# A change to a kernel

A Trainium2 kernel in raw Bass. Each change is traced through the code before it is run; then its result is given, and at the end why.

## The inputs

From the reference program:

~~~python
D_MODEL = 1024
BATCH = 1
SEQ = 512
DEPTH = 2
N_EVEN = (DEPTH + 1) // 2
N_ODD = DEPTH // 2
GLA_HEADS = 4
GLA_DK = 64
GLA_DV = 128
GLA_GATE_RANK = 16
GLA_GATE_TAU = 16.0
GLA_CHUNK = 64
DSA_HEADS = 4
DSA_HEAD_DIM = 128
IDX_HEADS = 8
IDX_DIM = 64
DSA_TOPK = 256
POOL_WINDOWS = (2, 4, 8, 16)
POOL_GROUPS = 4
POOL_CH = 128
SB_HEADS = 4
SB_HEAD_DIM = 128
BLOCK_Q = 128
ROPE_THETA = 10000.0
NORM_EPS = 1e-6
D_FF = ((8 * D_MODEL + 3 * 256 - 1) // (3 * 256)) * 256
AB_SPLITS = (GLA_HEADS * GLA_DK, GLA_HEADS * GLA_DK, GLA_HEADS * GLA_DV, GLA_GATE_RANK,
             GLA_HEADS * GLA_DV,
             DSA_HEADS * DSA_HEAD_DIM, DSA_HEADS * DSA_HEAD_DIM, DSA_HEADS * DSA_HEAD_DIM,
             IDX_HEADS * IDX_DIM, IDX_DIM, IDX_HEADS)
AB_IN = sum(AB_SPLITS)
D_MIX_AB = GLA_HEADS * GLA_DV + DSA_HEADS * DSA_HEAD_DIM
CD_SPLITS = (POOL_GROUPS * POOL_CH, SB_HEADS * SB_HEAD_DIM, SB_HEADS * SB_HEAD_DIM,
             SB_HEADS * SB_HEAD_DIM)
def setup_inputs(seed=0):
    out = dict(first_inputs(seed))
    for name, value in second_inputs(seed + 1).items():
        if name != "x":
            out[name + "_2"] = value
    for name, value in third_inputs(seed + 2).items():
        if name != "x":
            out[name + "_3"] = value
    return out
def setup_inputs(seed=0):
    import zlib
    import numpy as np
    out = dict(_drawn_inputs(seed))
    spreads = {}
    factors = {'gla_gate_b': 8.0,
     'dsa_q_norm': 3.217,
     'dsa_k_norm': 3.867,
     'ctx_3': 8.0,
     'c_ctx_3': 8.0,
     'b_mod_3': 8.0,
     'g_pre_mix_3': 7.602,
     'g_post_mix_3': 7.729,
     'g_pre_mlp_3': 7.663,
     'g_post_mlp_3': 8.0,
     'ret_decay_logit_3': 8.0,
     'sgu_w_s_3': 3.231,
     'sgu_b_s_3': 8.0,
     'sgu_norm_3': 8.0,
     'w_branch_a_3': 3.412,
     'w_branch_b_3': 3.709}
    for name, (base, spread) in spreads.items():
        noise = np.random.default_rng([zlib.crc32(name.encode()), seed]).standard_normal(out[name].shape)
        drawn = base * np.exp(spread * noise) if base else spread * noise
        out[name] = __import__('jax').numpy.asarray(drawn.astype(out[name].dtype))
    for name, factor in factors.items():
        out[name] = (out[name] * factor).astype(out[name].dtype)
    return out
~~~

## The kernel

This version passes the check below. Parts that the changes do not touch are left out, as marked.

~~~python
from contextlib import ExitStack, contextmanager
import numpy as np
import concourse.bass as bass
from concourse import mybir
F32 = mybir.dt.float32
F32R = mybir.dt.float32r
I32 = mybir.dt.int32
ALU = mybir.AluOpType
ACT = mybir.ActivationFunctionType
AX = mybir.AxisListType
P = 128
S = 512
D = 1024
KD = D // P
# ... lines 15 to 24 left out
RING = 4
SLOT = 8 * P
ADA_RING = 4
POOL = 58
SPLIT_RING = 2
ACT_ROWS = 8
TRIG = (12, 13, 10, 11)
FIRST_ROWS = (0, 2, 4, 6, 8, 14, 16, 18, 20, 22, 24, 26, 28, 34, 36, 38)
# ... lines 33 to 83 left out
def late_constants():
# ... lines 85 to 89 left out
    cols = np.tile(np.arange(64, dtype=np.float32), S // 64)
    freqs = (np.float32(10000.0) ** (-np.arange(32, dtype=np.float32) / 32)).astype(np.float32)
    ang = np.concatenate([rows[:, None] * freqs, cols[:, None] * freqs], axis=-1).astype(np.float64).T
# ... lines 93 to 105 left out
VECTORS = [
    ("mix_norm", 2 * D), ("ffn_norm", 2 * D), ("ada_b", 2 * 6 * D), ("gla_gate_b", 256), ("gla_out_norm", P),
    ("dsa_q_norm", P), ("dsa_k_norm", P), ("pool_scale", 4 * P), ("sb_q_norm", P), ("sb_k_norm", P),
    ("norm_mix_2", 2 * D), ("norm_ffn_2", 2 * D), ("norm_final_2", D), ("m_conv_w_2", 4 * D), ("m_conv_b_2", D),
    ("m_head_norm_2", D), ("c_b_in_2", 2 * D), ("c_dw_w_2", CONV * D), ("c_dw_b_2", D), ("c_ln_g_2", D),
    ("c_ln_b_2", D), ("c_b_out_2", D), ("f_conv_w_2", 2 * 3 * 2 * FF), ("f_conv_b_2", 2 * 2 * FF),
    ("b_mod_3", 6 * D), ("g_pre_mix_3", D), ("g_post_mix_3", D), ("g_pre_mlp_3", D), ("g_post_mlp_3", D),
# ... lines 113 to 118 left out
STAGES = [
    ("iq", "feat", 4, 8), ("ik", "feat", 1, 8), ("dv", "tok", 4, 8), ("gv", "tok", 4, 8), ("gq", "feat", 2, 8),
# ... lines 121 to 148 left out
def projection_keys():
    keys = []
    for name, kind, tiles, _ in STAGES:
        keys += [(name, t) for t in range(tiles)]
        if name == "ik":
            keys += [("iw", t) for t in range(NB)] + [("glow", 0)]
        if name == "mqk":
# ... lines 156 to 162 stand in the diff
    for t in range(1, 10):
        k += [("stat_d", t - 1)] if t <= 8 else []
        k += [("rot_d", t - 2)] if t >= 2 else []
    k += [("kdt", t) for t in range(2)] + [("att", h) for h in range(4)]
    units = [(b, h) for b in range(NB) for h in range(4)]
# ... lines 168 to 172 left out
    k += [("ss", 1), ("bc", 1), ("ss", 2), ("bc", 2)]
    k += [("stat_s", t) for t in range(8)] + [("z", 0, j) for j in range(NB)]
    for slot in range(SB_SLOTS):
# ... lines 176 to 180 left out
    k += [("ss", 3), ("bc", 3), ("ss", 4), ("bc", 4)]
    k += [("acol", 0)]
    for slot in range(10):
# ... lines 184 to 190 left out
    k += [("ss", 5), ("bc", 5), ("ss", 6), ("bc", 6), ("ssc", 0), *(("dw", t) for t in range(KD)), ("lnm", 0), ("lnv", 0), ("ss", 7), ("bc", 7)]
    k += [("ss", 8), ("ss", 9), ("bc", 9), ("bc", 8)]
# ... lines 193 to 198 left out
    k += [("ssy", 0), ("ss", 10), ("bc", 10), ("ssy", 1)]
# ... lines 200 to 226 left out
class Ring:
    def __init__(self, banks, full, empty, keys):
        self.banks, self.full_sem, self.empty_sem = banks, full, empty
        self.number = {key: n for n, key in enumerate(keys)}
# ... lines 231 to 236 left out
    def filled(self, key):
        return self.full_sem, self.number[key] + 1
    def emptied(self, key):
        n = self.number[key]
        return self.empty_sem[n % RING], n // RING + 1
class Chip:
    def __init__(self, nc, ctx, dram):
        self.dram = dram
        def sb(name, shape, dt=F32):
            return ctx.enter_context(nc.sbuf_tensor(name, shape, dt))
        def sem(name):
            return ctx.enter_context(nc.semaphore(name))
# ... lines 249 to 252 left out
        with ExitStack() as rows:
            self.ada = rows.enter_context(nc.sbuf_tensor("ada_ring", [P, (ADA_RING - 1) * D], F32))
            self.cond = rows.enter_context(nc.sbuf_tensor("cond", [P, 2 * D], F32))
        self.late_r = sb("late_rounded", [P, (ADA_RING + 1) * D], F32R)
        self.sq_const = sb("squares", [P, len(SQUARES) * P])
        self.other = sb("others", [P, sum(v.shape[1] for v in other_constants().values())])
        self.vec = sb("vectors", [P, NV])
# ... lines 260 to 263 left out
        self.mod = sb("mod", [P, 4 * 48])
        self.gain = sb("gain", [P, 9 * 8])
        self.acc = sb("ada_acc", [P, 8])
        self.small = sb("small", [P, 208])
# ... lines 268 to 276 left out
        with ExitStack() as mlstm:
            mlstm.enter_context(nc.sbuf_tensor("below_m_lo", [P, (KD + 36) * S], F32))
# ... lines 279 to 285 left out
        self.sgu_w = self.cond[:, 3 * S:4 * S]
        self.sgu_b = self.cond[:, 2 * S:3 * S]
        banks = [ctx.enter_context(nc.psum_tensor(n, [P, RING, S], F32)) for n in ("proj_banks", "mix_banks")]
        self.proj = Ring(banks[0], sem("proj_full"), [sem(f"proj_empty{i}") for i in range(RING)], projection_keys())
        self.mix = Ring(banks[1], sem("mix_full"), [sem(f"mix_empty{i}") for i in range(RING)], mixing_keys())
        self.landed = [sem(f"w_landed{i}") for i in range(RING)]
        self.first_rows = [sem(f"first_row{i}") for i in range(len(FIRST_ROWS))]
        self.ada_landed = [sem(f"ada_landed{i}") for i in range(ADA_RING)]
# ... lines 294 to 300 stand in the diff
            "p_head", "hm_ready", "hsq_ready", "den_abs", "u_ready", "u_centred", "u_sq", "u_normed", "u_act",
            "x_ready", "r_normed", "ctx_sq", "ctx_scaled", "hc_ready", "final_sq", "final_summed", "final_sum", "vs_var", "vs_std", "vs_ready", "lg_abs", "lg_ready", "table_arg", "table_ready",
            "pr_ready", "sgu_ready", "merged", "relu_ready", "mlp_raw", "mlp_hi", "mlp_mid", "y_sq", "y_summed", "out_ready", "out_stored",
        )}
        self.first_chunk, n = {}, 0
        self.first_split, m = {}, 0
        for s in STAGES:
            self.first_chunk[s[0]] = n
# ... lines 309 to 312 left out
    def T(self, i, n=1):
        return self.pool[:, i * S:(i + n) * S]
    def X(self, k):
        return self.x[:, k * S:(k + 1) * S]
    def H(self, k):
        return self.h[:, k * S:(k + 1) * S]
    def ada_slot(self, row):
        q = row % ADA_RING
        if q < ADA_RING - 1:
            return self.ada[:, q * D:(q + 1) * D]
        return self.cond[:, D:2 * D] if row < 80 else self.T(56, 2)
    def ada_has_landed(self, row):
        return self.ada_landed[row % ADA_RING], 16 * (row // ADA_RING + 1)
    def last_mid(self, n, raw=None, rows=None):
        raw, rows = raw or self.relu_raw, rows or self.ada
# ... lines 328 to 332 left out
    def late_tile(self, i):
        src = self.ada if i < 4 else self.cond
        return src[:, (i % 4) * S:(i % 4 + 1) * S]
# ... lines 336 to 357 left out
    def ctx(self, k):
        return self.ada[:, k * CTX:(k + 1) * CTX]
    def q_scale(self, h):
        return self.small[:, 192 + NB * h:192 + NB * (h + 1)]
    def k_scale(self, h):
        return self.small[:, 176 + NB * h:176 + NB * (h + 1)]
    def ctx_square(self, k):
        return self.cond[:, k * CTX:(k + 1) * CTX]
# ... lines 366 to 369 left out
    def m_limit(self, h):
        return self.cond[:, (h % 2) * S:(h % 2 + 1) * S]
    def m_floor(self, h):
        return self.cond[:, (2 + h % 2) * S:(3 + h % 2) * S]
# ... lines 374 to 390 left out
    def const(self, name):
        at = 0
        for k, v in other_constants().items():
            if k == name:
                return self.other[:, at:at + v.shape[1]]
            at += v.shape[1]
        raise KeyError(name)
    def v(self, name, k=0, n=1):
        return self.vec[:, VCOL[name] + k:VCOL[name] + k + n]
    def m(self, layer, part, k=0, n=1):
        at = 48 * layer + 8 * part + k
        return self.mod[:, at:at + n]
    def g(self, use, k=0, n=1):
        return self.gain[:, 8 * use + k:8 * use + k + n]
    def slot(self, chunk):
        i = chunk % RING
        return self.w[:, i * SLOT:(i + 1) * SLOT]
# ... lines 408 to 415 left out
    def link(self, ins):
        self.done(ins, self.chain)
    def done(self, ins, sem):
        ins.then_inc(sem, 1)
        self.eng.wait_ge(sem, self.next(sem))
# ... lines 421 to 425 left out
MODULATED = {0: (0, 0, 0, 1), 1: (1, 0, 3, 2), 2: (2, 1, 0, 3), 3: (3, 1, 3, 4), 9: (4, 2, 0, 6), 10: (5, 2, 3, 7)}
NORM_OF = {stage: r for r, stage in NORM_AFTER.items()}
PLAIN = {4: ("norm_mix_2", 0), 5: ("norm_ffn_2", 0), 6: ("norm_mix_2", 8), 7: ("norm_ffn_2", 8)}
PLAIN_SPLIT = (4, 5, 7)
SQ0, RSTD = 44, 54
def stat_count(norm):
    return norm if norm < 9 else norm - 1
def h_count(norm, k):
# ... lines 434 to 444 stand in the diff
    for stage in STAGES:
        name, kind, tiles, kt = stage
        first, total = c.first_chunk[name], chunks_of(stage)
        if kt == FT:
            split = c.first_split[name]
            with sp.Fori(0, 2) as i:
                for q in range(12):
                    sp.wait_ge(s["w_split"], i * 12 + (split + q - RING + 1))
                    w = pieces(kt)[q % 3] * P
                    src = d["w_" + name][bass.ds(i * 4 + q // 3, 1)].rearrange("o p f -> p (o f)")[:, (q % 3) * SLOT:(q % 3) * SLOT + w]
                    sp.dma_start(c.slot(first + q)[:, 0:w], src).then_inc(c.landed[(first + q) % RING], 16)
            continue
        looped = kind in ("loop", "branch")
# ... lines 458 to 465 stand in the diff
            use0 = proj.number[(name, 0)]
            with sp.Fori(1, total // RING) as i:
                for q in range(RING):
                    if kind == "branch":
                        if q < 3:
                            sp.wait_ge(s["w_split"], 3 * (i - 1) + (c.first_split[name] + q + 1))
                        else:
                            sp.wait_ge(proj.full_sem, 6 * (i - 1) + (use0 + 6))
                    elif name in SPLIT:
                        sp.wait_ge(s["w_split"], RING * (i - 1) + (c.first_split[name] + q + 1))
                    else:
                        sp.wait_ge(proj.full_sem, use0 + (RING // per) * (i - 1) + q // per + 1)
                    sp.dma_start(c.slot(first + q), d["w_" + name][bass.ds(i * RING + q, 1)].rearrange("o p f -> p (o f)")) \
                        .then_inc(c.landed[(first + q) % RING], 16)
    for k in range(KD):
        sp.wait_ge(s["out_ready"], k + 1)
        sp.dma_start(d["out"][k * P:(k + 1) * P, :], c.X(k)).then_inc(s["out_stored"], 16)
    sp.wait_ge(s["out_stored"], 16 * KD)
def chunk_use(c, chunk):
    name = [s[0] for s in STAGES if c.first_chunk[s[0]] <= chunk][-1]
    if name in SPLIT and (name != "br" or (chunk - c.first_chunk[name]) % 4 < 3):
        n = chunk - c.first_chunk[name]
        return c.sem["w_split"], c.first_split[name] + (n if name != "br" else 3 * (n // 4) + n % 4) + 1
    _, kind, tiles, kt = STAGE[name]
    n = chunk - c.first_chunk[name]
# ... lines 491 to 498 left out
def gpsimd_program(nc, pool, c):
    d, s = c.dram, c.sem
    row = lambda ap: ap.partition_broadcast(P)
    pool.dma_start(c.cond[:, 0:D], row(d["c"])).then_inc(s["c_loaded"], 16)
    for dst, src in (
        (c.T(31).bitcast(I32), row(d["positions"])),
        (c.wsmall[:, :], d["w_small"]), (c.gate_up[:, :], d["gla_gate_up"]), (c.m_bias[:, :], d["m_bias"]),
    ):
        pool.dma_start(dst, src).then_inc(s["setup"], 16)
    def modulation(first, count):
        dram = first + len(FIRST_ROWS)
        for q in range(ADA_RING):
            if first > 0:
                pool.wait_ge(s["ada_used"], first + q - ADA_RING + 1)
            pool.dma_start(c.ada_slot(first + q), d["ada"][dram + q]).then_inc(c.ada_landed[q], 16)
        with pool.Fori(1, count // ADA_RING) as i:
            for q in range(ADA_RING):
# ... lines 516 to 523 stand in the diff
    ):
        pool.dma_start(dst, src).then_inc(s["late"], 16)
    pool.wait_ge(s["gla_ready"], 2)
    modulation(32, 48)
    pool.wait_ge(*c.proj.filled(("up0", 2 * FT - 1)))
    pool.dma_start(c.pool_w, d["pool_w"]).then_inc(s["pool_loaded"], 16)
    pool.wait_ge(s["ada_used"], 80)
    pool.dma_start(c.cond[:, 0:D], row(d["c_3"])).then_inc(s["cond_loaded"], 16)
    pool.dma_start(c.cond[:, D:2 * D], row(d["c_ctx_3"])).then_inc(s["cond_loaded"], 16)
    modulation(80, 48)
    pool.wait_ge(s["m_lo_ready"], KD)
    pool.dma_start(c.ada[:, 0:KD * CTX].rearrange("p (k t) -> p k t", k=KD), d["ctx"].rearrange("(k p) t -> p k t", p=P)).then_inc(s["ctx_loaded"], 16)
    pool.wait_ge(*c.proj.filled(("dn2", 7)))
    for t in range(KD):
        for n, k in enumerate(range(CONV - PE_TAPS[t], CONV)):
# ... lines 539 to 542 left out
    pool.wait_ge(*c.mix.filled(("ss", 9)))
# ... lines 544 to 548 left out
def tensor_program(nc, pe, c):
    s, proj, mix, T, H = c.sem, c.proj, c.mix, c.T, c.H
    mm = nc.tensor.matmul
    def open_bank(ring, key):
        pe.wait_ge(*ring.may_fill(key))
        return ring.bank(key)
    def feature_tile(name, t, rhs, n=S, ready=None):
        bank = open_bank(proj, (name, t))
        per = pieces(STAGE[name][3])
        k = 0
        for q, size in enumerate(per):
            chunk = c.first_chunk[name] + t * len(per) + q
            pe.wait_ge(*c.chunk_landed(chunk))
            for i in range(size):
                if ready is not None:
                    pe.wait_ge(*ready(k))
                last = mm(bank[:, 0:n], c.slot(chunk)[:, i * P:(i + 1) * P], rhs(k), start=k == 0, stop=k == sum(per) - 1)
                k += 1
        last.then_inc(proj.full_sem, 1)
    def first_pair(name, r, lo):
        split0 = c.first_split[name]
        keep_clock(open_bank(proj, (name, 0)))
        for k in range(KD):
            pe.wait_ge(s["h_rounded"], 8 * SPLIT_NORMS.index(r) + k + 1)
            w = slice(k * P, (k + 1) * P)
# ... lines 574 to 579 left out
        for t in range(2):
            for k in range(KD):
                pe.wait_ge(s["h_ready"], h_count(r, k))
                last = mm(proj.bank((name, t)), c.hi(split0 + t)[:, k * P:(k + 1) * P], lo(k), start=False, stop=k == KD - 1)
            last.then_inc(proj.full_sem, 1)
    def pair_step(name, k, hi, lo, first=0):
        split0, w = c.first_split[name], slice(k * P, (k + 1) * P)
        for t in range(2):
            bank = open_bank(proj, (name, t)) if k == first else proj.bank((name, t))
            if k == first:
# ... lines 590 to 594 left out
    def split_loop(name, hi, lo, ready, norm=None, started=False):
# ... lines 596 to 598 left out
        def four_tiles(i, first=0):
            for j in range(first, 4):
# ... lines 601 to 603 left out
                for q, size in enumerate(per):
                    n = j * len(per) + q
                    pe.wait_ge(s["w_split"], i * (4 * len(per)) + (split0 + n + 1))
                    for b in range(size):
                        if j == 0 and ready is not None and ready(k) is not None:
                            pe.wait_ge(*ready(k))
# ... lines 610 to 625 left out
        bank, n = open_bank(proj, (name, t)), c.first_split[name] + t
# ... lines 627 to 650 left out
    def token_tiles(name, part, lhs, toks=4, between=None):
        for q in range(4):
            chunk = c.first_chunk[name] + 4 * part + q
# ... lines 654 to 664 left out
    def sum_squares(key, ready, tile, count, n=S, first=0, end=None):
        bank = open_bank(mix, key) if first == 0 else mix.bank(key)
        for k in range(first, end or count):
            pe.wait_ge(*ready(k))
            last = mm(bank[:, 0:n], c.square("ones"), tile(k), start=k == 0, stop=k == count - 1)
        if end is None:
# ... lines 671 to 677 left out
    def norm(r):
        n = stat_count(r)
        if r > 0:
            keep_clock(open_bank(mix, ("ss", r)))
# ... lines 682 to 690 left out
        if r > 0:
            keep_clock(open_bank(mix, ("bc", r)))
        pe.wait_ge(s["rstd_ready"], r + 1)
        spread_rows(r, 1)
    def row_sums(r, squares, first, last):
        bank = (open_bank(mix, ("ss", r)) if first else mix.bank(("ss", r)))[0:4, 0:P]
        for j in range(NB):
            ins = mm(bank, c.const("pick")[:, 4 * j:4 * j + 4], squares[:, j * P:(j + 1) * P], start=first and j == 0,
# ... lines 699 to 701 left out
    def spread_rows(r, at):
        bank = open_bank(mix, ("bc", r))
        for j in range(NB):
            last = mm(bank[:, j * P:(j + 1) * P], c.const("sel")[0:4, j * P:(j + 1) * P], T(RSTD)[0:4, at * P:(at + 1) * P], start=True, stop=True)
        last.then_inc(mix.full_sem, 1)
    def swap(key, name, src):
        mm(open_bank(mix, key), c.square(name), src, start=True, stop=True).then_inc(mix.full_sem, 1)
    def h_ready(r):
        return lambda k: (s["h_ready"], h_count(r, k))
    def h_tok(k, t):
        return c.h[:, k * S + t * P:k * S + (t + 1) * P]
# ... lines 713 to 724 stand in the diff
                bank = open_bank(proj, ("iw", n))
                for k in range(KD):
                    last = mm(bank[:, 0:8], h_tok(k, n), c.wsmall[:, 32 * k + 16:32 * k + 24], start=k == 0, stop=k == 7)
                last.then_inc(proj.full_sem, 1)
            bank = open_bank(proj, ("glow", 0))
            for k in range(KD):
                last = mm(bank[0:16, :], c.wsmall[:, 32 * k:32 * k + 16], H(k), start=k == 0, stop=k == 7)
            last.then_inc(proj.full_sem, 1)
    def value_half(n):
        q, half = n // 2, n % 2
        chunk = c.first_chunk["dv"] + q
        pe.wait_ge(*c.chunk_landed(chunk))
        for t in range(2 * half, 2 * half + 2):
# ... lines 738 to 742 left out
    pe.wait_ge(s["iq_ready"], 5)
# ... lines 744 to 757 left out
    for name in ("gq", "gk"):
        for t in range(STAGE[name][2]):
            feature_tile(name, t, H)
    def gla_transpose(t):
        if t == 0:
            pe.wait_ge(s["gla_ready"], 2)
        bank = open_bank(mix, ("kdt", t))
# ... lines 765 to 767 left out
    def gla_scores(h):
        bank, r = open_bank(mix, ("att", h)), 64 * (h % 2)
        for n in range(NB):
            w = slice(n * P, (n + 1) * P)
# ... lines 772 to 775 left out
        bank = open_bank(mix, ("kv", t, e))
# ... lines 777 to 782 left out
    def gla_values(h):
# ... lines 784 to 786 left out
        bank = open_bank(mix, ("o", h))
        for n in range(NB):
            w = slice(n * P, (n + 1) * P)
# ... lines 790 to 797 left out
        bank = proj.bank(("gr", t)) if half else open_bank(proj, ("gr", t))
# ... lines 799 to 830 left out
    for t in range(10):
# ... lines 832 to 842 left out
        if 2 <= t <= 5:
            pe.wait_ge(s["head_normed"], t - 1)
# ... lines 845 to 858 left out
    pe.wait_ge(s["head_roped"], 8)
# ... lines 860 to 898 left out
    def stick_scores(h):
        pe.wait_ge(s["head_normed"], 4 + h + 1)
# ... lines 901 to 904 left out
    def stick_sums(h):
        pe.wait_ge(s["sp_ready"], h + 1)
        sp = T(34 + 3 * (h % 2), 3)
# ... lines 908 to 919 left out
        bank = open_bank(mix, ("sb", h))
# ... lines 921 to 930 left out
        if slot in SB_SCORES:
            stick_scores(SB_SCORES[slot])
        if slot in SB_SUMS:
            stick_sums(SB_SUMS[slot])
        if slot in SB_VALUES:
# ... lines 936 to 944 left out
        bank, squares = open_bank(mix, ("stat_s", t - 1)), T(20 + (t - 1) % 2)
# ... lines 946 to 972 left out
        bank = open_bank(proj, key)
# ... lines 974 to 978 left out
    bank = open_bank(mix, ("acol", 0))
    for j in range(NB):
        last = nc.tensor.transpose(bank[:, 4 * j:4 * j + 4], T(29)[0:4, j * P:(j + 1) * P], c.square("ident")[0:4, 0:4])
# ... lines 982 to 1039 left out
        bank = open_bank(mix, ("dw", t - 1))
# ... lines 1041 to 1073 left out
    for t in range(9):
        if t < 8:
            if t == 0:
                pe.wait_ge(s["h_ready"], h_count(9, KD - 1))
# ... lines 1078 to 1082 left out
    pe.wait_ge(s["head_roped"], 16)
# ... lines 1084 to 1118 left out
        bank = open_bank(mix, ("four", t))
# ... lines 1120 to 1124 left out
        bank = open_bank(mix, ("sgu", t))
# ... lines 1126 to 1135 left out
    with pe.Fori(0, 4) as i:
        for j in range(12):
# ... lines 1138 to 1151 left out
            at = (0, 4, 6)[g - 3]
            for k, src in enumerate(srcs):
                last = mm(proj.banks[:, u % RING, :], c.slot(ch)[:, (at + k) * P:(at + k + 1) * P], src,
# ... lines 1155 to 1161 left out
    sum_squares(("ssy", 1), lambda k: (s["y_summed"], KD - 2) if k == 0 else proj.emptied(("dnr", KD - 1)), lambda k: H((4, y_square(KD - 1))[k]), 2)
ATT = (16, 20, 21, 9)
TRI = (0, 512, 896, 1152, 1280)
RP = (24, 25, 26, 53, 54, 55)
MIXED_M = 12
def scalar_program(nc, act, c):
    s, proj, mix, T, H, X = c.sem, c.proj, c.mix, c.T, c.H, c.X
    st = Steps(act, s["act_chain"])
    def f(out, in_, func, **kw):
        return nc.scalar.activation(out, in_, func, **kw)
    def copy_out(ring, key, dst, func=ACT.Copy, rows=P, n=S, **kw):
        act.wait_ge(*ring.filled(key))
        st.last(f(dst, ring.bank(key)[0:rows, 0:n], func, **kw), ring.emptied(key))
    eps = c.const("eps")
    def root(key, dst, count, n=S):
        copy_out(mix, key, dst, ACT.Sqrt, n=n, scale=1.0 / count, bias=eps)
    def round_h(r, k):
        act.wait_ge(s["h_raw"], 8 * PLAIN_SPLIT.index(r) + k + 1)
        st.done(f(c.norm_hi(r, k), H(k), ACT.Copy), s["h_rounded"])
    def round_chunk(name, n):
        split, chunk = c.first_split[name] + n, c.first_chunk[name] + n
# ... lines 1183 to 1189 left out
    def round_ahead(name, i, j):
        split, chunk = c.first_split[name] + j + SPLIT_RING, c.first_chunk[name] + j + SPLIT_RING
        act.wait_ge(c.landed[chunk % RING], i * 16 + 16 * (chunk // RING + 1))
        st_round(f(c.hi(split), c.slot(chunk), ACT.Copy))
    def round_down(layer):
        for n in range(SPLIT_RING, 3 * KD):
# ... lines 1196 to 1202 left out
            if layer == 3 and n >= 3 * KD - KD:
                k = n - 3 * KD + KD
                act.wait_ge(s["ctx_scaled"], k + 1)
                st.done(f(c.ctx(k), c.ctx(k), ACT.Identity, scale=c.g(6, k), bias=c.m(3, 0, k)), s["hc_ready"])
# ... lines 1207 to 1212 left out
            if k == KD - 1:
                prepare(NORM_OF[name])
            square(NORM_OF[name], k)
    def set_table(func):
# ... lines 1217 to 1223 stand in the diff
            act.wait_ge(s["x_ready"], KD + k + 1)
        st.done(f(T(SQ0 + k), X(k), ACT.Square), s["sq_ready"])
        if r == 8:
            st.done(f(H(k), X(k), ACT.Square, scale=c.v("norm_final_2", k)), s["final_sq"])
# ... lines 1228 to 1231 left out
    def norm(r):
# ... lines 1233 to 1235 left out
                    prepare(r)
                square(r, k)
        act.wait_ge(*mix.filled(("ss", r)))
        ins = f(T(RSTD)[0:4, 0:P], mix.bank(("ss", r))[0:4, 0:P], ACT.Sqrt, scale=1.0 / D, bias=eps[0:4, :])
# ... lines 1240 to 1246 stand in the diff
                round_h(r, k)
    def final_norms():
        act.wait_ge(s["final_sum"], 1)
        both = T(RSTD)[0:4, 2 * P:3 * P]
        f(both, both, ACT.Sqrt, scale=1.0 / D, bias=c.const("eps_squared")[0:4, :]).then_inc(s["final_sum"], 1)
        f(T(RSTD)[0:4, 0:P], mix.bank(("ss", 8))[0:4, 0:P], ACT.Sqrt, scale=1.0 / D, bias=eps[0:4, :]).then_inc(mix.emptied(("ss", 8))[0], 1)
        shift_and_round(9)
    def shift_and_round(r):
        use, layer, part, ready = MODULATED[r]
        act.wait_ge(s["mod_ready"], ready)
        for k in range(KD):
            act.wait_ge(s["xn_ready"], 8 * list(MODULATED).index(r) + k + 1)
            if r in SPLIT_NORMS:
                st.done(f(c.norm_hi(r, k), H(k), ACT.Identity, bias=c.m(layer, part, k)), s["h_rounded"])
            else:
                f(H(k), H(k), ACT.Identity, bias=c.m(layer, part, k)).then_inc(s["h_ready"], 1)
    def head_stat(ring, key, raw, sq, scale=1.0):
# ... lines 1264 to 1270 stand in the diff
    act.wait_ge(s["constants"], 16 * 2)
    norm(0)
# ... lines 1273 to 1282 stand in the diff
        copy_out(proj, ("iw", n), c.small[:, 8 + 8 * n:16 + 8 * n], n=8, scale=(8 ** -0.5) * (64 ** -0.5))
    copy_out(proj, ("glow", 0), T(53)[0:16, :], rows=16)
    n = 0
    for b in range(1, NB):
        for h in range(8):
            if n >= 2:
                act.wait_ge(s["idx_used"], n - 1)
            copy_out(mix, ("idx", b, h), T(20 + n % 2)[:, 0:P * (b + 1)], ACT.Relu, n=P * (b + 1))
            n += 1
    for t in range(4):
        copy_out(proj, ("dv", t), T(34 + t))
    for t in range(2):
        act.wait_ge(*mix.filled(("gate", t)))
        f(T(54 + t), mix.bank(("gate", t)), ACT.Identity, bias=c.v("gla_gate_b", t))
        st.last(f(T(56 + t), mix.bank(("gate", t)), ACT.Abs, bias=c.v("gla_gate_b", t)), mix.emptied(("gate", t)))
    st.link(f(T(56, 2), T(56, 2), ACT.Exp, scale=-1.0))
    st.done(f(T(56, 2), T(56, 2), ACT.Ln, bias=c.const("one")), s["gate_ready"])
    for t in range(4):
        copy_out(proj, ("gv", t), T(30 + t))
    for t in range(2):
        copy_out(proj, ("gq", t), T(26 + t), scale=64 ** -0.5)
    for t in range(2):
        copy_out(proj, ("gk", t), T(28 + t))
    for n in range(2, 4):
        trig(n)
    for t in range(2):
        act.wait_ge(s["span_ready"], t + 1)
# ... lines 1310 to 1313 left out
        last = T(56 + t).rearrange("p (n c) -> p n c", c=CHUNK)[:, :, CHUNK - 1:CHUNK]
        st.done(f(c.small[:, 40 + 8 * t:48 + 8 * t].unsqueeze(2), last, ACT.Exp, scale=1 / 16), s["decay_ready"])
    for t in range(9):
        if 2 <= t < 4:
            act.wait_ge(s["head_normed"], t - 1)
# ... lines 1319 to 1326 left out
    for t in range(2):
        copy_out(mix, ("kdt", t), T(14 + t))
# ... lines 1329 to 1331 left out
    def gla_evict(key):
# ... lines 1333 to 1335 left out
        if kind == "stat_o":
            copy_out(mix, ("stat_o", 0), T(52)[:, 0:P], ACT.Sqrt, n=P, scale=1.0 / P, bias=eps)
        if kind == "gr" and key[2] == 1:
            copy_out(proj, ("gr", t), T(22 + t))
    units = [(b, h) for b in range(NB) for h in range(4)]
    for n in range(len(units) + 2):
        if n < 16:
# ... lines 1343 to 1345 left out
            st.done(f(z, z, ACT.Exp, scale=c.q_scale(h)[:, b:b + 1], bias=c.small[:, 56 + n % 2:57 + n % 2],
                      accum_out=c.small[:, 58 + n % 2:59 + n % 2]), s["p_ready"])
# ... lines 1348 to 1386 left out
    for t in range(9):
        if t < 8:
            if 2 <= t < 4:
                act.wait_ge(s["head_normed"], 4 + t - 1)
# ... lines 1391 to 1409 left out
        st.link(f(l, l, ACT.Exp, scale=-1.0))
        st.done(f(l, l, ACT.Ln, bias=c.const("one")), s["z_ready"])
# ... lines 1412 to 1418 left out
    for slot in range(SB_SLOTS):
# ... lines 1420 to 1426 left out
        if slot in SB_SCORES:
            softplus_parts(SB_SCORES[slot])
        if slot in SB_SUMS:
            stick_weights(SB_SUMS[slot])
        if slot in SB_VALUES:
# ... lines 1432 to 1467 left out
    def round_head(h):
        for k in range(2):
            act.wait_ge(s["mixed"], 4 + 2 * h + k + 1)
            f(c.mout_hi(2 * h + k), H(2 * h + k), ACT.Copy).then_inc(s["m_hi"], 1)
    for slot in range(12):
# ... lines 1473 to 1542 left out
    for k in range(KD):
        act.wait_ge(s["u_normed"], k + 1)
        st.done(f(H(k), T(11 + k), ACT.Silu, scale=c.v("c_ln_g_2", k), bias=c.v("c_ln_b_2", k)), s["u_act"])
        f(c.cout_hi(k), H(k), ACT.Copy).then_inc(s["u_hi"], 1)
# ... lines 1547 to 1563 left out
    for t in range(8):
        if t >= 2:
            act.wait_ge(s["head_roped"], 8 + t - 1)
# ... lines 1567 to 1573 left out
        for n, (at, width) in enumerate(TABLES):
# ... lines 1575 to 1607 left out
    def gate_tiles(i, last=False):
# ... lines 1609 to 1624 left out
    gate_tiles(3, last=True)
# ... lines 1626 to 1636 left out
    def relu_tiles(i, last=False):
# ... lines 1638 to 1646 left out
    for k in range(KD):
# ... lines 1648 to 1653 left out
        f(H(y_square(k)), c.late_tile(k), ACT.Square).then_inc(proj.emptied(("dnr", k))[0], 1)
# ... lines 1655 to 1674 left out
TAPS_BEFORE = [sum(PE_TAPS[:t]) for t in range(KD + 1)]
PAD = S + CONV - 1
def diagonal(c, t, n):
    at = (TAPS_BEFORE[t] + n) * P
# ... lines 1679 to 1684 left out
def vector_program(nc, dve, c):
    s, proj, mix, T, H, X, small = c.sem, c.proj, c.mix, c.T, c.H, c.X, c.small
    st = Steps(dve, s["dve_chain"])
    v = nc.vector
    def tt(out, a, b, op):
        return v.tensor_tensor(out, a, b, op)
# ... lines 1691 to 1696 left out
    def ada_row(row, cond, column):
        dve.wait_ge(*c.ada_has_landed(row))
        w = c.ada_slot(row)
        v.tensor_tensor_reduce(w, w, cond, 1.0, 0.0, ALU.mult, ALU.add, column).then_inc(s["ada_used"], 1)
# ... lines 1701 to 1705 left out
    def add_bias(layer, first, n, bias, at):
        cols = c.mod[:, 48 * layer + first:48 * layer + first + n]
        st.link(tt(cols, cols, c.v(bias, at + first, n), ALU.add))
# ... lines 1709 to 1720 left out
    def inverse_root(r):
        dve.wait_ge(*mix.emptied(("ss", r)))
        st.done(v.reciprocal(T(RSTD)[0:4, P:2 * P], T(RSTD)[0:4, 0:P]), s["rstd_ready"])
# ... lines 1724 to 1734 left out
    def scale_tiles(r):
        dve.wait_ge(*mix.filled(("bc", r)))
        rstd = mix.bank(("bc", r))
        for k in range(KD):
            if r in MODULATED:
                st.done(stt(H(k), X(k), c.g(MODULATED[r][0], k), rstd, ALU.mult, ALU.mult), s["xn_ready"])
            else:
                name, at = PLAIN[r]
                ins = stt(H(k), X(k), c.v(name, at + k), rstd, ALU.mult, ALU.mult)
                if r in SPLIT_NORMS:
                    st.done(ins, s["h_raw"])
                else:
                    ins.then_inc(s["h_ready"], 1)
                    dve.wait_ge(s["h_ready"], h_count(r, k))
        dve.sem_inc(*mix_release(mix, ("bc", r)))
        if r in SPLIT_NORMS:
            for k in range(KD):
                dve.wait_ge(s["h_rounded"], 8 * SPLIT_NORMS.index(r) + k + 1)
                hi = c.norm_hi(r, k).bitcast(F32)
                if r in MODULATED:
                    use, layer, part, _ = MODULATED[r]
                    ins = stt(c.norm_lo(r, k), H(k), c.m(layer, part, k), hi, ALU.add, ALU.subtract)
                else:
                    ins = tt(c.norm_lo(r, k), H(k), hi, ALU.subtract)
                ins.then_inc(s["h_ready"], 1)
                dve.wait_ge(s["h_ready"], h_count(r, k))
    def rest_chunk(name, n):
        split, chunk = c.first_split[name] + n, c.first_chunk[name] + n
# ... lines 1763 to 1765 left out
    def rest_ahead(name, i, j):
        split, chunk = c.first_split[name] + j + SPLIT_RING, c.first_chunk[name] + j + SPLIT_RING
# ... lines 1768 to 1775 left out
    def residual(stage, gate=None, bias=None, after=None):
        r = [r for r in NORM_AFTER if NORM_AFTER[r] == stage][0]
        for k in range(KD):
# ... lines 1779 to 1787 left out
            elif bias is not None:
                ins = stt(X(k), proj.bank(key), bias(k), X(k), ALU.add, ALU.add)
# ... lines 1790 to 1796 left out
    def rotation_table(n):
# ... lines 1798 to 1800 left out
        st.link(ts(T(42), T(41), 1 / (2 * np.pi), ALU.mult, phase / (2 * np.pi), ALU.add))
        st.link(ts(T(42), T(42), ROUND, ALU.add, ROUND, ALU.subtract))
        st.link(stt(out, T(42), -TURN[0], T(41), ALU.mult, ALU.add))
        st.link(stt(out, T(42), -TURN[1], out, ALU.mult, ALU.add))
        st.link(stt(out, T(42), -TURN[2], out, ALU.mult, ALU.add))
# ... lines 1806 to 1821 stand in the diff
        rotation_table(n)
    dve.wait_ge(s["trig_ready"], 2)
    st.link(ts(T(13), T(13), c.const("sign_i"), ALU.mult))
    def rotate(key, dst, src, cos, sin, tmp, sem):
        dve.wait_ge(*mix.filled(key))
        st.last(tt(tmp, mix.bank(key), sin, ALU.mult), mix.emptied(key))
        st.link(tt(dst, src, cos, ALU.mult))
        st.done(tt(dst, dst, tmp, ALU.add), sem)
    for t in range(5):
        rotate(("rot_i", t), T(t), T(5 + t), T(12), T(13), T(31), s["iq_ready"])
# ... lines 1832 to 1834 left out
    for b in range(1, NB):
# ... lines 1836 to 1838 left out
        for h in range(8):
            rel, w = T(20 + n % 2), small[:, 8 + 8 * b + h:9 + 8 * b + h]
            dve.wait_ge(*mix.emptied(("idx", b, h)))
            if h == 0:
                st.link(ts(score[:, 0:P * b], rel[:, 0:P * b], w, ALU.mult))
                st.done(stt(score[:, P * b:width], rel[:, P * b:width], w, c.square("causal_neg"), ALU.mult, ALU.add), s["idx_used"])
            else:
                st.done(stt(score[:, 0:width], rel[:, 0:width], w, score[:, 0:width], ALU.mult, ALU.add), s["idx_used"])
            n += 1
    top8 = small[:, 120:128]
# ... lines 1849 to 1858 left out
    dve.wait_ge(s["gate_ready"], 1)
    for t in range(2):
# ... lines 1861 to 1866 left out
        st.done(tt(g.rearrange("p (n c) -> p n c", c=CHUNK), bn[:, :, CHUNK - 1:CHUNK].broadcast_to([P, NCH, CHUNK]),
                   bn, ALU.subtract), s["span_ready"])
# ... lines 1869 to 1871 left out
    for t in range(2):
        dve.wait_ge(s["decay_ready"], t + 1)
# ... lines 1874 to 1877 left out
        st.done(tt(T(26 + t), T(26 + t), e[3], ALU.mult), s["gla_ready"])
# ... lines 1879 to 1972 left out
    def ada_in_loop(i, q, layer, ctx):
# ... lines 1974 to 1981 left out
        v.tensor_tensor_reduce(w, w, c.cond[:, 0:D], 1.0, 0.0, ALU.mult, ALU.add, c.acc[:, q:q + 1]).then_inc(s["ada_used"], 1)
        dve.wait_ge(s["ada_used"], i * 4 + row + 1)
    def ada_columns(i, layer, ctx):
        done = 11 * (layer - 1)
        for n in range(2 if ctx else 1):
            to = 48 * layer if n == 0 else 3 * 48
            v.tensor_copy(c.mod[:, bass.ds(i * 4 + to, 4)], c.acc[:, 4 * n:4 * n + 4]).then_inc(s["ada_copied"], 1)
# ... lines 1989 to 2037 left out
    def pooled(g):
        dve.wait_ge(*proj.emptied(("cu", g)))
        src = T(g)
        for n in range(g + 1):
            sh, dst = 2 ** n, T(4 + n % 2)
            st.link(tt(dst[:, sh:S], src[:, sh:S], src[:, 0:S - sh], ALU.add))
            st.link(v.tensor_copy(dst[:, 0:sh], src[:, 0:sh]))
            src = dst
# ... lines 2046 to 2062 left out
    def softplus(h):
        z, sp = T(28 + 3 * (h % 2), 3)[:, 0:TRI[4]], T(34 + 3 * (h % 2), 3)[:, 0:TRI[4]]
# ... lines 2065 to 2083 left out
    for slot in range(SB_SLOTS):
        if slot < 8:
            rest_s(8 + slot + SPLIT_RING)
        if slot in SB_SUMS:
            stick_left(SB_SUMS[slot])
        if slot in SB_SOFT:
            softplus(SB_SOFT[slot])
        if slot in SB_VALUES:
# ... lines 2092 to 2108 left out
        bank = proj.bank(("mqk", t))
# ... lines 2110 to 2171 left out
    for slot in range(12):
# ... lines 2173 to 2283 left out
    def final_norms():
        both = T(RSTD)[0:4, 2 * P:3 * P]
        dve.wait_ge(*mix.filled(("ss", 9)))
        st.link(ts(both, mix.bank(("ss", 8))[0:4, 0:P], EPS, ALU.mult))
        tt(both, both, mix.bank(("ss", 9))[0:4, 0:P], ALU.add).then_inc(s["final_sum"], 1)
        dve.wait_ge(s["final_sum"], 2)
        dve.sem_inc(*mix_release(mix, ("ss", 9)))
        st.done(v.reciprocal(T(RSTD)[0:4, 3 * P:4 * P], both), s["rstd_ready"])
        dve.wait_ge(*mix.emptied(("ss", 8)))
        st.done(v.reciprocal(T(RSTD)[0:4, P:2 * P], T(RSTD)[0:4, 0:P]), s["rstd_ready"])
        scale_tiles(9)
        dve.wait_ge(*mix.filled(("bc", 8)))
        for k in range(KD):
            st.done(stt(X(k), X(k), c.v("norm_final_2", k), mix.bank(("bc", 8)), ALU.mult, ALU.mult), s["x_ready"])
        dve.sem_inc(*mix_release(mix, ("bc", 8)))
# ... lines 2299 to 2308 left out
    own, before, after = (T(at, 2)[:, 0:width] for at, width in TABLES)
# ... lines 2310 to 2352 left out
    for t in range(2):
        key = ("sgu", t)
        dve.wait_ge(*mix.filled(key))
        for g in range(2):
            r = slice(64 * g, 64 * g + 64)
            bias = c.sgu_b[r, (2 * t + g) * P:(2 * t + g + 1) * P].unsqueeze(1).broadcast_to([64, NB, P])
# ... lines 2359 to 2366 left out
    def branch_tiles(i, last=False):
        for n in range(2):
# ... lines 2369 to 2377 left out
            for g in range(3):
# ... lines 2379 to 2381 left out
                dst = out if g == 0 else T(30)
                tt(dst, proj.banks[:, u % RING, :], T(24 + 3 * n + g), ALU.mult).then_inc(proj.empty_sem[u % RING], 1)
# ... lines 2384 to 2394 left out
    branch_tiles(3, last=True)
    def post_norm(stage, r, y, at, gain, sem):
# ... lines 2397 to 2400 left out
        for k in range(KD):
            st.link(stt(y(at + k), y(at + k), c.g(gain, k), T(RSTD), ALU.mult, ALU.mult))
            st.done(tt(X(k), X(k), y(at + k), ALU.add), sem)
# ... lines 2404 to 2406 left out
    def square_tiles(i, last=False):
        for j in range(4):
# ... lines 2409 to 2416 left out
            at = i * (4 * S)
# ... lines 2418 to 2475 left out
def lay_out(a):
# ... lines 2477 to 2502 left out
    small = np.concatenate([ab[:, 1024:1040], ab[:, 3664:3672], mw[:, 3072:3080]], 1)
# ... lines 2504 to 2531 left out
~~~

## The check

Each version is built for the chip and then run in the instruction-level simulator with its race detector on. The run must end, and the outputs must be finite and agree with the reference within bounds. A version can fail by a data race, a semaphore race, a deadlock, NaN or inf, wrong values, a read of memory that it has not written, or a refusal by the build. The simulator fills memory that was never written with NaN and refuses most reads of bytes that still belong to an earlier tile.

## Change 1, to the kernel above

~~~diff
--- before.py
+++ after.py
@@ -156,7 +156,7 @@
             keys += [("mi", 0), ("mf", 0)]
     return keys
 def mixing_keys():
-    k = [("ss", 0), ("bc", 0)]
+    k = [("ss", 0), ("bc", 0), ("shifts", 0)]
     k += [("rot_i", t) for t in range(5)]
     k += [("idx", b, h) for b in range(1, NB) for h in range(8)]
     k += [("gate", t) for t in range(2)]
@@ -294,7 +294,7 @@
         self.sem = {n: sem(n) for n in (
             "x_loaded", "c_loaded", "constants", "squares_in", "setup", "late", "pool_loaded", "dft_loaded", "cond_loaded", "ctx_loaded", "late_tables", "act_chain", "dve_chain",
             "sq_summed", "rstd_ready", "cond_ready", "pos_ready", "trig_ready", "ada_used", "ada_copied", "ada_first", "mod_ready", "sq_ready", "xn_ready", "h_ready",
-            "iq_ready", "idx_used", "gate_ready", "span_ready", "decay_ready", "gla_ready", "head_normed", "head_roped",
+            "shift_ready", "iq_ready", "idx_used", "gate_ready", "span_ready", "decay_ready", "gla_ready", "head_normed", "head_roped",
             "state_ready", "gla_var", "gr_ready", "mixed", "max_ready", "p_ready", "pn_ready",
             "gla_hi", "gla_lo", "dsa_hi", "pool_hi", "sb_hi", "m_hi", "m_lo_ready", "u_hi", "u_lo", "merged_hi", "merged_lo", "pooled", "z_ready", "k_scaled", "sp_ready", "lw_ready", "w_ready", "wneg_ready",
             "diag_ready", "convolved", "conv_init", "conv_act", "mid_raw", "mid_rounded", "mid_ready", "w_rounded", "w_split", "w_used", "h_raw", "h_rounded", "m_gate", "m_rows", "m_guard", "e_arg", "e_ready",
@@ -434,11 +434,12 @@
     return 8 * (norm if norm < 8 else norm - 1) + k + 1
 def sync_program(nc, sp, c):
     d, s = c.dram, c.sem
-    for dst, src in ((c.other, d["others"]), (c.vec, d["vectors"])):
-        sp.dma_start(dst[:, :], src).then_inc(s["constants"], 16)
-    sp.dma_start(c.x[:, :].rearrange("p (k t) -> p k t", k=KD), d["x"].rearrange("(k p) t -> p k t", p=P)).then_inc(s["x_loaded"], 16)
-    for r in range(ACT_ROWS, len(FIRST_ROWS)):
-        sp.dma_start(c.T(FIRST_ROWS[r], 2), d["ada"][r]).then_inc(c.first_rows[r], 16)
+    sp.dma_start(c.other[:, :], d["others"]).then_inc(s["constants"], 16)
+    for half in range(2):
+        k = slice(half * KD // 2, (half + 1) * KD // 2)
+        sp.dma_start(c.x[:, :].rearrange("p (k t) -> p k t", k=KD)[:, k, :], d["x"].rearrange("(k p) t -> p k t", p=P)[:, k, :]) \
+            .then_inc(s["x_loaded"], 16)
+    sp.dma_start(c.vec[:, :], d["vectors"]).then_inc(s["constants"], 16)
     proj = c.proj
     def load(stage, n, chunk):
         sp.dma_start(c.slot(chunk), d["w_" + stage][n]).then_inc(c.landed[chunk % RING], 16)
@@ -458,8 +459,13 @@
         for n in range(RING if looped else total):
             if first + n >= RING:
                 sp.wait_ge(*chunk_use(c, first + n - RING))
+            if RING <= first + n < RING + 3:
+                sp.wait_ge(*c.mix.filled(("shifts", 0)))
             load(name, n, first + n)
             if first + n == 1:
+                for r in range(ACT_ROWS):
+                    sp.dma_start(c.T(FIRST_ROWS[r], 2), d["ada"][r]).then_inc(c.first_rows[r], 16)
+            if first + n == 3:
                 sp.dma_start(c.sq_const[:, :], d["squares"]).then_inc(s["squares_in"], 16)
         if looped:
             per = len(pieces(kt))
@@ -516,8 +522,8 @@
                 pool.wait_ge(s["ada_used"], i * ADA_RING + (first + q - ADA_RING + 1))
                 pool.dma_start(c.ada_slot(first + q), d["ada"][bass.ds(i * ADA_RING + (dram + q), 1)].rearrange("o p f -> p (o f)")) \
                     .then_inc(c.ada_landed[q], 16)
+    pool.wait_ge(c.first_rows[-1], 16)
     pool.wait_ge(c.first_rows[ACT_ROWS - 1], 16)
-    pool.wait_ge(c.first_rows[-1], 16)
     modulation(0, 32)
     for dst, src in (
         (c.sgu_norm[:, :], row(d["sgu_norm"])), (c.small[:, 0:8], row(d["decay"])),
@@ -713,12 +719,20 @@
     pe.wait_ge(s["constants"], 16 * 2)
     norm(0)
     pe.wait_ge(s["squares_in"], 16)
-    for t in range(6):
-        if t < 5:
-            feature_tile(*(("iq", t) if t < 4 else ("ik", 0)), H, ready=h_ready(0))
-        if t >= 1:
-            pe.wait_ge(*proj.emptied(("iq", t - 1) if t < 5 else ("ik", 0)))
-            swap(("rot_i", t - 1), "swap32", T(5 + t - 1))
+    for t in range(3):
+        feature_tile("iq", t, H, ready=(lambda k: (s["xn_ready"], k + 1)) if t == 0 else None)
+    pe.wait_ge(s["shift_ready"], 1)
+    bank = open_bank(mix, ("shifts", 0))
+    for t in range(3):
+        for k in range(KD):
+            last = mm(bank[:, t:t + 1], c.slot(c.first_chunk["iq"] + t)[:, k * P:(k + 1) * P], c.m(0, 0, k), start=k == 0, stop=k == KD - 1)
+    last.then_inc(mix.full_sem, 1)
+    feature_tile("iq", 3, H, ready=h_ready(0))
+    for t in range(1, 6):
+        if t == 4:
+            feature_tile("ik", 0, H)
+        pe.wait_ge(*proj.emptied(("iq", t - 1) if t < 5 else ("ik", 0)))
+        swap(("rot_i", t - 1), "swap32", T(5 + t - 1))
         if t == 4:
             pe.wait_ge(s["setup"], 16 * 4)
             for n in range(NB):
@@ -1217,7 +1231,7 @@
         st.link(f(c.small[:, 160:161], eps, func))
     def square(r, k):
         if r == 0:
-            act.wait_ge(s["x_loaded"], 16)
+            act.wait_ge(s["x_loaded"], 16 * (1 + 2 * k // KD))
         elif r in NORM_AFTER:
             act.wait_ge(*proj.emptied((NORM_AFTER[r], k)))
         else:
@@ -1240,7 +1254,7 @@
         ins.then_inc(mix.emptied(("ss", r))[0], 1)
         if r in SPLIT_UP:
             round_chunk(SPLIT_UP[r], 1)
-        if r in MODULATED:
+        if r in MODULATED and r > 0:
             shift_and_round(r)
         elif r in SPLIT_NORMS:
             for k in range(KD):
@@ -1264,7 +1278,7 @@
         act.wait_ge(*ring.filled(key))
         f(raw, ring.bank(key), ACT.Copy, scale=scale)
         st.last(f(sq, ring.bank(key), ACT.Square), ring.emptied(key))
-    for r in range(ACT_ROWS):
+    for r in range(ACT_ROWS, len(FIRST_ROWS)):
         act.dma_start(T(FIRST_ROWS[r], 2), c.dram["ada"][r]).then_inc(c.first_rows[r], 16)
     act.wait_ge(s["c_loaded"], 16)
     st.done(f(c.cond[:, 0:D], c.cond[:, 0:D], ACT.Silu), s["cond_ready"])
@@ -1273,10 +1287,18 @@
     def trig(n):
         act.wait_ge(s["pos_ready"], n + 1)
         st.done(f(T(TRIG[n]), T(TRIG[n]), ACT.Sin), s["trig_ready"])
+    act.wait_ge(s["shift_ready"], 1)
+    act.wait_ge(*proj.filled(("iq", 2)))
+    for k in range(KD):
+        f(H(k), H(k), ACT.Identity, bias=c.m(0, 0, k)).then_inc(s["h_ready"], 1)
+    shifts = c.small[:, 176:179]
+    copy_out(mix, ("shifts", 0), shifts, n=3)
+    act.wait_ge(s["setup"], 16 * 4)
+    for t in range(3):
+        copy_out(proj, ("iq", t), T(5 + t), ACT.Identity, bias=shifts[:, t:t + 1])
     for n in range(2):
         trig(n)
-    act.wait_ge(s["setup"], 16 * 4)
-    for t in range(5):
+    for t in range(3, 5):
         key = ("iq", t) if t < 4 else ("ik", 0)
         copy_out(proj, key, T(5 + t))
     for n in range(NB):
@@ -1806,16 +1828,20 @@
         if phase:
             st.link(ts(out, out, phase, ALU.add))
         st.done(ts(out, out, 3.1415925, ALU.min, -3.1415925, ALU.max), s["pos_ready"])
+    def first_rows(first, end):
+        for r in range(first, end):
+            dve.wait_ge(c.first_rows[r], 16)
+            at = FIRST_ROWS[r]
+            st.link(v.tensor_tensor_reduce(T(at, 2), T(at, 2), c.cond[:, 0:D], 1.0, 0.0, ALU.mult, ALU.add, c.mod[:, r:r + 1]))
     dve.wait_ge(s["cond_ready"], 1)
-    for r, at in enumerate(FIRST_ROWS):
-        if r == len(FIRST_ROWS) - 2:
-            inverse_root(0)
-        dve.wait_ge(c.first_rows[r], 16)
-        st.link(v.tensor_tensor_reduce(T(at, 2), T(at, 2), c.cond[:, 0:D], 1.0, 0.0, ALU.mult, ALU.add, c.mod[:, r:r + 1]))
+    first_rows(ACT_ROWS, len(FIRST_ROWS))
     dve.wait_ge(s["constants"], 16 * 2)
-    add_bias(0, 0, 16, "ada_b", 0)
+    add_bias(0, 8, 8, "ada_b", 0)
     gains(0, 0, 1, "mix_norm", 0)
     norm(0)
+    first_rows(0, ACT_ROWS)
+    cols = c.mod[:, 0:8]
+    st.done(tt(cols, cols, c.v("ada_b", 0, 8), ALU.add), s["shift_ready"])
     dve.wait_ge(s["setup"], 16 * 4)
     st.link(v.tensor_copy(T(40), T(31).bitcast(I32)))
     for n in range(2):
~~~

### Trace

**Step 1. Hunks.**
- `mixing_keys`: `("shifts", 0)` becomes key 2 of the mix ring. Every later key moves by one, so it moves one bank.
- Semaphores: adds `shift_ready`.
- `sync_program` head: others, then x in two halves on `x_loaded`, then vectors. Rows 8 to 15 leave this queue.
- `sync_program` loads: chunks 4 to 6 also wait for `shifts` filled. Rows 0 to 7 are issued after chunk 1, squares after chunk 3.
- `gpsimd_program`: the two first-row waits swap order.
- `tensor_program`: iq 0 to 2 run on the unshifted H, then `shifts`, then iq 3, then swaps with ik at t = 4.
- `scalar_program` `square`: the wait becomes `16 * (1 + 2 * k // KD)`.
- `norm` on ACT: no `shift_and_round(0)`.
- ACT row DMAs: rows 8 to 15.
- ACT evictions: H shifted after iq 2, `shifts` copied to `small[:, 176:179]`, iq 0 to 2 evicted with a bias.
- `vector_program`: `first_rows` helper, bias split in two, `shift_ready`. The call `inverse_root(0)` is removed.

**Step 2. Ring numbers.** ss0 = 0, bc0 = 1, shifts = 2, rot_i 0 = 3. `filled(("shifts", 0))` is `mix.full_sem` at 3. The three groups of matmuls end in one `last.then_inc`, so the count agrees. Other mix users take bank and counts from `number`. Whether a hidden line hard-codes a mix bank cannot be told. iq 0 to 3 are proj 0 to 3 and ik is 4, which needs bank 0 emptied. PE fills iq 3 before that, so no cycle arises there.

**Step 3. Weight slots for `shifts`.** PE reads slots 0, 1 and 2 a second time. Could chunk 4 land in slot 0 first? Chunk 4's load waits for `chunk_use` of chunk 0, which only covers the first read. The added `sp.wait_ge(*c.mix.filled(("shifts", 0)))` covers chunks 4, 5 and 6. Chunk 7 takes slot 3, which `shifts` does not read. Rows 0 to 7, which `shift_ready` needs, are issued after chunk 1, ahead of that wait, so the queue does not block itself.

**Step 4. The shift product.** Stationary `c.slot(t)` is [128,128], moving `c.m(0, 0, k)` is [128,1], and the output is one PSUM column. Each group finishes before the next start. The Trainium skill's PSUM page says a first matmul clears bits and not data, so columns 0 and 1 survive the later starts. `pe.wait_ge(s["shift_ready"], 1)` precedes the reads. W^T(h + shift) equals W^T h plus the copied column, so the algebra holds.

**Step 5. H, written twice.** DVE writes H(k) and raises `xn_ready`. PE iq 0 waits `k + 1`, and iq 1 and 2 follow on the same engine. ACT overwrites H only after `proj.filled(("iq", 2))`, a count of 3. MATMULs complete in program order per the skill's tensor page, so all three tiles have finished reading. iq 3 waits `h_ready(0)`, raised 8 times by ACT. This place is sound.

**Step 6. Tile reuse.** Evictions go to T(5), T(6) and T(7), inside rows 2 and 3 at T(4,2) and T(6,2). ACT waits for `shift_ready`, which DVE raises after all its row reductions. Trig outputs 12 and 13 and scratch 40 to 42 meet none of the row tiles. The bias columns 176 to 178 belong to `k_scale`, used only by later stick-breaking work. `copy_out` ends in `st.last`, whose body is left out, so whether it waits for the write before the next bias read is not printed.

**Step 7. Bias split.** Rows 8 to 15 fill `mod[:, 8:16]`. `add_bias(0, 8, 8, "ada_b", 0)` adds vector columns 8 to 15. The shift columns 0 to 7 get theirs later. Part 1 is the gain and part 0 the shift, which matches.

**Step 8. x in two halves.** SP issues, with no wait between them, two DMAs, k = 0:4 and k = 4:8, each `.then_inc(s["x_loaded"], 16)`. On ACT, k = 0 gives 2*0//8 = 0, so the wait is 16. For k = 3, 6//8 = 0, again 16. For k = 4, 8//8 = 1, so 32, and k = 7 gives 32. The later wait takes the full total and is sound. Does 16 mean the first half has landed? The skill's DMA page says up to 16 engines each post their own +1, and that two DMAs in flight on one semaphore can meet the lower threshold with a mix of increments. Same-queue issue does not order completion. Ten increments of half 0 and six of half 1 also meet it. By that count alone ACT could square `X(0)` while part of half 0 is still unwritten. After that wait `f(T(SQ0 + k), X(k), ACT.Square)` follows directly. Other printed shared counts, `constants` at 32 and `setup` at 64, wait for the whole sum, and the first rows have one semaphore each. The suspicion is of a semaphore race, with a data race on x behind it.

**Step 9. The removed `inverse_root(0)`.** It was the visible producer of `rstd_ready` for norm 0. PE's `norm(0)` has `pe.wait_ge(s["rstd_ready"], r + 1)`, so it needs 1. DVE's `norm` is left out and no hunk touches it. If it also called `inverse_root` for r = 0, the old code would have raised `rstd_ready` twice, and PE's wait for 2 at norm 1 would have passed early. This suggests that `norm(0)` does not call it. Then PE never fills `("bc", 0)`, DVE stops in `scale_tiles(0)` at `mix.filled(("bc", 0))`, and the run hangs. The body is unseen, so this rests on inference, but a strong one.

**Step 10. GpSimd waits.** Rows 7 and 15 each have their own semaphore, waited at 16. The swap in order changes nothing.

**Step 11. Weighing.** Two suspicions stand. The wait for 16 on `x_loaded` is wholly in printed lines, and is met at ACT's first square, before anything depends on `rstd_ready`. The missing reciprocal comes later, at PE's spread for norm 0, and would hang the run if no race were reported. The forecast is a semaphore race on `x_loaded`, with a deadlock as the second possibility.

Verdict before the run: it fails with a semaphore race (chance of passing: 4 in 100).

### Result

The version deadlocked.

~~~text
DeadlockException: Deadlock detected!
simulate(): machine quiescent with 13 timeline(s) still parked — deadlock:
  Core 0: DVE waits for PE, PE waits for DVE.
  The program has branches, so an instruction said to be still to come may never run.
  Core 0: DVE is stuck at I-12617 (TensorScalarPtr, kernel.py:1718): mix_full (Sem105) is 1 and must be >= 2. PE I-1635 (Matmult, kernel.py:711) would add 1, but comes 4 instructions after I-1631, where PE is stuck; 285 more instructions would add to it.
  Core 0: PE is stuck at I-1631 (EventSemaphore, just before kernel.py:711): rstd_ready (Sem148) is 0 and must be >= 1. DVE I-13648 (Reciprocal, kernel.py:1745) would add 1, but comes 650 instructions after I-12617,
~~~

## Trying a fix

Step 9 found it: DVE needs `mix_full` 2 and has 1, while PE needs `rstd_ready` 1 and has 0; the message's last sentence is cut. `inverse_root(0)` must return before `norm(0)`. Step 8's shared `x_loaded` also gets a second semaphore, so each half counts alone.

~~~diff
--- before.py
+++ after.py
@@ -295,5 +295,5 @@
             "x_loaded", "c_loaded", "constants", "squares_in", "setup", "late", "pool_loaded", "dft_loaded", "cond_loaded", "ctx_loaded", "late_tables", "act_chain", "dve_chain",
             "sq_summed", "rstd_ready", "cond_ready", "pos_ready", "trig_ready", "ada_used", "ada_copied", "ada_first", "mod_ready", "sq_ready", "xn_ready", "h_ready",
-            "shift_ready", "iq_ready", "idx_used", "gate_ready", "span_ready", "decay_ready", "gla_ready", "head_normed", "head_roped",
+            "x_rest", "shift_ready", "iq_ready", "idx_used", "gate_ready", "span_ready", "decay_ready", "gla_ready", "head_normed", "head_roped",
             "state_ready", "gla_var", "gr_ready", "mixed", "max_ready", "p_ready", "pn_ready",
             "gla_hi", "gla_lo", "dsa_hi", "pool_hi", "sb_hi", "m_hi", "m_lo_ready", "u_hi", "u_lo", "merged_hi", "merged_lo", "pooled", "z_ready", "k_scaled", "sp_ready", "lw_ready", "w_ready", "wneg_ready",
@@ -439,5 +439,5 @@
         k = slice(half * KD // 2, (half + 1) * KD // 2)
         sp.dma_start(c.x[:, :].rearrange("p (k t) -> p k t", k=KD)[:, k, :], d["x"].rearrange("(k p) t -> p k t", p=P)[:, k, :]) \
-            .then_inc(s["x_loaded"], 16)
+            .then_inc(s["x_rest" if half else "x_loaded"], 16)
     sp.dma_start(c.vec[:, :], d["vectors"]).then_inc(s["constants"], 16)
     proj = c.proj
@@ -1232,5 +1232,5 @@
     def square(r, k):
         if r == 0:
-            act.wait_ge(s["x_loaded"], 16 * (1 + 2 * k // KD))
+            act.wait_ge(s["x_rest" if k >= KD // 2 else "x_loaded"], 16)
         elif r in NORM_AFTER:
             act.wait_ge(*proj.emptied((NORM_AFTER[r], k)))
@@ -1839,4 +1839,5 @@
     add_bias(0, 8, 8, "ada_b", 0)
     gains(0, 0, 1, "mix_norm", 0)
+    inverse_root(0)
     norm(0)
     first_rows(0, ACT_ROWS)
~~~

`inverse_root(0)` needs only ACT's emptying of `("ss", 0)`, which does not depend on DVE's shift rows, so `rstd_ready` reaches 1 and PE can fill `("bc", 0)`. Each half of x now has its own full count of 16. The new risks are one more semaphore against the limit, and a later fault in the `shifts` path that the deadlock hid. Steps 3 to 6 found that path sound, so a pass is likely. Chance of passing: 82 in 100.

The patched version passed the check.

The pass confirms that restoring `inverse_root(0)` cures the hang. The `x_rest` lines were not run alone, so they are unproven; the patched version was not run on a chip. No part of the change is undone, but the reciprocal now follows all of rows 8 to 15, the bias and the gains, where the old loop placed it before its last two rows. "Steps 3 to 6 found that path sound" is too much: step 6 left open whether `st.last` waits for the write.

## Why change 1 failed

The deciding rule comes from the code and the message: an increment must be reachable without passing the wait that depends on it. Before the change, the call inside the row loop raised the semaphore ahead of `norm(0)`. A chip would be harmed as well (not run): the Trainium skill's page on debugging hangs lists an unsatisfiable set of semaphore waits as a usual cause of a kernel hang.

The trace in hindsight. Step 9 found the cause, including both waits and the right reading of `norm(0)`. Step 11 went wrong by ranking it below step 8. Step 9 had called the hang a strong inference, and step 11 made it only the second possibility. The old code called `inverse_root(0)` outside `norm(0)`, and a second call inside would have put `rstd_ready` one ahead, so the call was very likely the sole producer for norm 0. The body of DVE's `norm` is left out, but the runs bear this out: the message places the next `Reciprocal` that would raise `rstd_ready` 650 instructions after the one where DVE is stuck. The hang then comes on every schedule. Step 11 assumed without checking that the possible race on `x_loaded` would be reported first.

Step 8's arithmetic stands: 16 for k = 0 to 3 and 32 for k = 4 to 7. By the Trainium skill's DMA page, a shared semaphore at 16 does not prove that the first half has landed. The second half's increment is ordered neither after the wait for 16 nor after the increments which that wait counts. The run got past the squares and reported only the deadlock: ACT had already waited for `constants` at 32, and SP issues vectors, the second DMA of that count, after both halves of x on the same queue. In the patched version the second half signals `x_rest`, and each half is waited at 16 on its own semaphore.

To carry over. When a rewritten loop drops a call that sat inside it, find the semaphore the call raised and look for another producer that is reachable before the waits on it. If there is none, rank that hang above a possible race that has not been checked against the engine's earlier waits.
